# Two-layer transformer: differential attention, band pooling, cross-attention, feed-forward blocks and layer norms

A Trainium2 kernel in Tile, and a series of changes to it. Each change is traced through the code, then its result is given.

The kernel runs two layers over 512 tokens of width 1024, kept in four SBUF tiles `X`, with a mixer (differential attention or band pooling), a cross-attention to 256 memory rows and two feed-forward blocks in each layer. Most fp32 matmul operands are split into an F32R high part (ScalarE copy) and an F32R low part (VectorE subtraction), and `mm3` adds three TensorE products of these parts into a PSUM bank. Python generators interleave the blocks: `weave` advances a side generator whenever the main one has issued enough estimated matmul time. Weights arrive by DMA in `raw` tiles, are split into `wh` and `wl` slots, and share these slots in rotation by tag. Tile derives the semaphores from the accesses of each tile, and `issue_after` and `queue_behind` add order edges on one engine.

## The inputs

The reference program's inputs, by name, type and shape:

~~~text
x: float32 [1, 512, 1024]
mem: float32 [1, 256, 1024]
positions: int32 [1, 512]
ffn_w_in: float32 [2, 2, 1024, 5632]
ffn_w_out: float32 [2, 2, 2816, 1024]
ln_g: float32 [2, 4, 1024]
ln_b: float32 [2, 4, 1024]
da_w_qkv: float32 [1, 1024, 3072]
da_w_o: float32 [1, 1024, 1024]
da_lam_q: float32 [1, 2, 64]
da_lam_k: float32 [1, 2, 64]
da_subln_g: float32 [1, 128]
pool_w: float32 [1, 4, 256, 256]
pool_b: float32 [1, 4, 256]
pool_scale: float32 [1, 1024]
ret_w_qkvg: float32 [0, 1024, 6144]
ret_w_o: float32 [0, 2048, 1024]
xa_wq: float32 [2, 1024, 1024]
xa_wkv: float32 [2, 1024, 2048]
xa_wo: float32 [2, 1024, 1024]
~~~

## The kernel

This version passes the check below. Parts that the changes do not touch are left out, as marked.

~~~python
import math
from contextlib import ExitStack, contextmanager, nullcontext
import numpy as np
import concourse.bass as bass
import concourse.tile as tile
from concourse import mybir
F32 = mybir.dt.float32
F32R = mybir.dt.float32r
I32 = mybir.dt.int32
AF = mybir.ActivationFunctionType
ALU = mybir.AluOpType
AX = mybir.AxisListType
PSUM = bass.MemoryType.PSUM
P = 128
D = 1024
S = 512
NT = S // P
KC = D // P
DFF = 2816
FC = DFF // P
DEPTH = 2
MEM = 256
ALPHA = (2 * DEPTH) ** 0.25
EPS = 1e-5
DA_H = 8
DA_DK = 64
XA_H = 4
WINDOWS = (2, 4, 8, 16)
LAM_INIT = 0.8 - 0.6 * math.exp(-0.3 * 0)
NEG = -float(2.0**100)
BAND = P + 16
LEAD, GAP = 6000, 900
MAIN = (
    ("v", (0, 0)), ("v", (0, 2)), ("qk", 0), ("v", (1, 0)), ("qk", 1), ("v", (1, 2)),
    ("qk", 2), ("v", (2, 0)), ("qk", 3), ("v", (2, 2)),
    ("qk", 4), ("v", (3, 0)), ("qk", 5), ("v", (3, 2)), ("qk", 6),
    ("sums", 2), ("qk", 7), ("sums", 6),
)
W = dict(
    scores=5.8,
    turn=(1.0, 1.0, 1.2, 1.5),
    out=(0.8, 0.8, 1.2, 2.0),
    scale=0.8,
    last=1.0,
)
STEPS = (
    ("mix", 0), ("mix", 1), ("mix", 2), ("turn", 0), ("mix", 3), ("turn", 1), ("last", 0),
    ("out", 0), ("turn", 2), ("out", 1), ("turn", 3), ("out", 2), ("out", 3),
)
SC_ORDER = (0, 1, 2, 3)
HALVES = (slice(0, DA_DK), slice(DA_DK, P))
FFN_TURNS = (((0, 1, 2), ()), ((3, 4), (0, 1)), ((5, 6), (2, 3)), ((7, 8), (4, 5)), ((9, 10), (6, 7)))
FFN_LAST = (8, 9, 10)
GATES = {"xa": (1, 2)}
LAST = ((0, 0), (0, 1), (1, 0), (1, 1), (0, 2), (1, 2), (0, 3), (1, 3))
TURNS = ((1, 2), (0, 3))
APART, ROUND, LINE = {"ffn": 64, "da": 448, "pool": 64}, 512, 480
INV_FREQ_BITS = (
    0x3F800000, 0x3F3FF911, 0x3F0FF59A, 0x3ED7E89B, 0x3EA1E89B, 0x3E72D423, 0x3E361887, 0x3E088D77,
    0x3DCCCCCD, 0x3D99940D, 0x3D6655C2, 0x3D2CBA15, 0x3D0186E3, 0x3CC2434F, 0x3C91AD39, 0x3C5A7BF2,
# ... lines 61 to 63 left out
def _two_pi_pieces():
    two_pi = 2.0 * math.pi
    pieces, rest = [], two_pi
    for bits in (11, 11, 11):
        e = math.floor(math.log2(abs(rest)))
        unit = 2.0 ** (e - bits + 1)
        c = math.floor(rest / unit) * unit
        pieces.append(c)
        rest -= c
    pieces.append(rest)
    return pieces
def shape_constants():
    p = np.arange(P)
    ident = np.eye(P, dtype=np.float32)
    mask = np.where(p[None, :] > p[:, None], np.float32(NEG), np.float32(0.0)).astype(np.float32)
    quarter, half, e = (p // 32) % 2, (p // 16) % 2, p % 16
    inv = np.array(INV_FREQ_BITS, dtype=np.uint32).view(np.float32)
    rope = np.stack([inv[quarter * 16 + e], np.where(half == 0, -1.0, 1.0)], axis=1).astype(np.float32)
    band = np.zeros((P, 4, 2, BAND), np.float32)
    t = np.arange(BAND)
    for g, w in enumerate(WINDOWS):
        for first in (0, 1):
            cnt = np.minimum(t + 1, w) if first else np.full(BAND, w)
            inside = (t[None, :] >= p[:, None]) & (t[None, :] - p[:, None] < w)
            band[:, g, first, :] = inside * (np.float32(1.0) / cnt.astype(np.float32))[None, :]
            band[:, g, first, :P] -= ident
    return {"ident": ident, "mask": mask, "rope": rope, "band": band}
WAIT = object()
def drain(units):
    for _ in units:
        pass
def few(units, n):
    for _ in range(n):
        next(units, None)
class Trunk:
    def __init__(self, tc, a, out, upto=8):
        self.tc, self.nc, self.a, self.out, self.upto = tc, tc.nc, a, out, upto
        self.side, self.late, self.gates = [], [], []
        self.ln_next_gb, self.kv_bufs = None, 8
        self.apart = APART["ffn"]
    def warm(self, tile, bank, n):
        for _ in range(n):
            self.nc.tensor.matmul(bank, tile[:, :P], tile[:, P:], start=True, stop=True)
    def split(self, hi, lo, src):
        return (
            self.nc.scalar.copy(hi, src),
            self.nc.vector.tensor_sub(lo, src, hi.bitcast(F32)),
        )
    def split_scaled(self, hi, lo, src, scale):
        self.nc.scalar.activation(hi, src, AF.Copy, scale=scale)
        self.nc.vector.scalar_tensor_tensor(
            lo, src, scale, hi.bitcast(F32), ALU.mult, ALU.subtract
        )
    def act(self, tag, shape=(P, S), dtype=F32R):
        return self.phase[tag].tile(list(shape), dtype, tag=tag, name=tag, bufs=self.bufs[tag])
    def pair(self, tag, shape=(P, S)):
        return self.act(tag, shape), self.act(tag, shape)
    def pool(self, name, **k):
        return self.tc.tile_pool(name=name, bufs=1, reuse_waits="tile", **k)
    def pad(self, ctx, nbytes):
        if nbytes:
            pool = ctx.enter_context(self.pool("pad"))
            pool.tile([P, nbytes // 4], F32, tag="pad", name="pad")
    def to_x(self, ctx):
        self.pad(ctx, ROUND - self.apart)
    def to_w(self, ctx):
        self.pad(ctx, self.apart)
    @contextmanager
    def phase_pool(self, gain, spare, **bufs):
        self.gain, self.spare, self.bufs, self.phase = gain, spare, bufs, {}
        with ExitStack() as ctx:
            for t in bufs:
                if t == "_x":
                    self.to_x(ctx)
                elif t == "_w":
                    self.to_w(ctx)
                else:
                    self.phase[t] = self.stage.get(t) or ctx.enter_context(self.pool(t))
            yield
    @contextmanager
    def stage_pools(self, w, raw, order):
        with ExitStack() as ctx:
            self.stage = {}
            for n in order:
                if n == "wh" == order[0]:
                    self.to_w(ctx)
                if n == "mem":
                    self.to_x(ctx)
                self.stage[n] = ctx.enter_context(self.pool(n))
            self.banks = {n: ctx.enter_context(self.pool(n, space=PSUM)) for n in ("px", "py", "yz")}
            self.w_bufs, self.raw_bufs, self.aux_turn = w, raw, 0
            self.raw_rows = 2 if raw == dict(raw=4) else 4
            yield
    def raw_tile(self, shape, tag="raw"):
        return self.stage[tag].tile([P] + list(shape), F32, tag=tag, name=tag, bufs=self.raw_bufs[tag])
    def mm(self, name):
        return self.mmp.tile([P, S], F32, tag="mm", name=name)
    def aux(self, name, tag=None):
        if tag is None:
            tag = list(self.banks)[self.aux_turn % 3]
            self.aux_turn += 1
        return self.banks[tag].tile([P, S], F32, tag=tag, name=name, bufs=2)
    def small(self, tag, shape=(P, 2)):
        return self.smallp.tile(list(shape), F32, tag=tag, name=tag)
    def tmp(self, tag, shape=(P, S)):
        return self.act(tag, shape, F32)
    def mm3(self, out, w, x, start, stop, again=False):
        mm = self.nc.tensor.matmul
        self.first_mm = mm(out, w[0], x[0], start=start, stop=False, skip_group_check=again)
        mm(out, w[0], x[1], start=False, stop=False, skip_group_check=again)
        self.last_mm = mm(out, w[1], x[0], start=False, stop=stop, skip_group_check=again)
        return 3 * max(107, out.shape[-1] * 0.42)
    def weave(self, main, side, gap, lead=0):
        self.clock, credit, weight = 0, -lead, 1.0
        for ns in main:
            ns = ns or 0
            self.clock += ns
            credit += ns
            while credit >= gap * weight:
                credit -= gap * weight
                weight = next(side, WAIT)
                if weight is WAIT:
                    credit, weight = 0, 1.0
                weight = weight or 1.0
        self.clock = float("inf")
        drain(side)
    def raw(self, shape, src):
        t = self.raw_tile(shape)
        self.nc.sync.dma_start(t, src)
        return t
    def raw_cols(self, w, c0, width=256):
        raw = self.raw_tile((8, 256))
        self.last_load = self.nc.sync.dma_start(
            raw[:, :, :width], w[:, c0 : c0 + width].rearrange("(k p) n -> p k n", p=P)
        )
        return raw
    def split_weights(self, hi, lo, src):
        if not self.gates:
            return self.split(hi, lo, src)
        gate = self.gates.pop(0)
        act, dve = self.turned if gate == NT and not self.late else self.ends[min(gate, NT - 1)]
        with self.tc.issue_after(act.ins):
            self.nc.scalar.copy(hi, src)
        with self.tc.issue_after(dve.ins):
            self.nc.vector.tensor_sub(lo, src, hi.bitcast(F32))
    def hl(self, shape):
        return (
            self.stage["wh"].tile(shape, F32R, tag="wh", name="wh", bufs=self.w_bufs),
            self.stage["wl"].tile(shape, F32R, tag="wl", name="wl", bufs=self.w_bufs),
        )
    def cols(self, raw, j):
        w = self.hl([P, 8, P])
        self.split_weights(w[0], w[1], raw[:, :, j * P : (j + 1) * P])
        return w
    def cols_rope(self, c0, wait=False):
        nc = self.nc
        w = self.hl([P, 8, P])
        raw = self.raw_block(self.a["da_w_qkv"][0][:, c0 : c0 + P].rearrange("(k p) n -> p k n", p=P))
        src = raw.rearrange("p a b -> p (a b)").rearrange("p (c h q e) -> p c q h e", h=2, q=2, e=16)
        hi, lo = (t.rearrange("p k (m q h e) -> p (k m) q h e", m=2, q=2, h=2) for t in w)
        nc.scalar.copy(hi, src)
        with self.tc.issue_after(self.turned[1].ins) if wait else nullcontext():
            for q in range(2):
                self.last_low = nc.vector.tensor_sub(
                    lo[:, :, q], src[:, :, q], hi[:, :, q].bitcast(F32)
                )
        return w
    def wide(self, raw):
        got = []
        for j in range(0, 8, 4):
            t = self.hl([P, 4, 256])
            self.split_weights(t[0], t[1], raw[:, j : j + 4])
            got += [(t[0][:, i], t[1][:, i]) for i in range(4)]
        return got
    def rows(self, w, k0, kn, c0, homes=None):
        got = []
        for k in range(0, kn, self.raw_rows):
            n = min(self.raw_rows, kn - k)
            raw = self.raw_tile((self.raw_rows, S))
            r0 = (k0 + k) * P
            self.nc.sync.dma_start(
                raw[:, :n], w[r0 : r0 + n * P, c0 : c0 + S].rearrange("(k p) n -> p k n", p=P)
            )
            if homes:
                for j in range(n):
                    t = homes[k + j]()
                    self.split(t[0], t[1], raw[:, j])
                    got.append(t)
                continue
            for j in range(0, n, 2):
                t = self.hl([P, 2, S])
                self.split_weights(t[0], t[1], raw[:, j : j + 2])
                got += [(t[0][:, i], t[1][:, i]) for i in range(2)]
        return got
    def xs(self, k, t0=0, t1=S):
        h, j = divmod(k, 4)
        return self.xh[h][:, j, t0:t1], self.xl[h][:, j, t0:t1]
    def project(self, out, w, parts=((0, S),)):
        for t0, t1 in parts:
            for k in range(KC):
# ... lines 264 to 275 left out
    def begin_ln(self, layer, i, scale):
        self.ln_scale, self.ln_at = scale, (layer, i)
        self.ln_gb = self.load_gains(layer, i) if self.ln_next_gb is None else self.ln_next_gb
        self.ln_next_gb = None
        self.ends = []
        self.ln_next = ("pool" if layer else "da", "xa", "ffn", "ffn")[i]
        self.next_gates = GATES.get(self.ln_next, ())
        self.ln_sums = [
            self.smallp.tile([P, 2], F32, tag=f"sums{t}", name="sums", bufs=1) for t in range(NT)
        ]
        self.last_ln = layer * 4 + i + 1 == self.upto
        self.make_xt = not self.last_ln and self.ln_next != "pool"
        if self.make_xt:
            self.new_xt()
    def ln_add(self, t, half, scale, ps):
        X = self.X[t][:, half * S : (half + 1) * S]
# ... lines 292 to 322 left out
    def last_summed(self, c0, ps):
# ... lines 324 to 362 left out
        for y, c in zip(self.end_y, halves):
            nc.vector.scalar_tensor_tensor(X[:, c], y, e["var"], b[:, c], ALU.mult, ALU.add)
            nc.sync.dma_start(self.out[(NT - 1) * P :, c], X[:, c])
    def summed(self, half, t, scale, ps):
        self.ln_add(t, half, scale, ps)
        if self.late and (half, t) in TURNS:
            self.turn_late(len(self.late) - 1)
        if half:
            self.ln_token(t)
    def turn_late(self, wait=0):
        while self.late[wait:]:
            t = self.late.pop(0)
            for half in range(2):
                self.turn(t, half)
    def new_xt(self):
        self.xh = [self.xtp.tile([P, 4, S], F32R, tag="xh", name="xh") for _ in range(2)]
        self.xl = [self.xtp.tile([P, 4, S], F32R, tag="xl", name="xl") for _ in range(2)]
        self.factors = self.factor_views()
    def turn(self, t, half, tag="px"):
        bank = tag if "ra" in self.stage else self.turn_banks and self.turn_banks[half]
        pt = self.aux("pt", bank).rearrange("p (c n) -> p c n", c=4)
# ... lines 384 to 394 left out
    def queue_behind(self, ins, first):
        info = mybir.DependencyInfo(mybir.DependencyClass.NoSync, mybir.DependencyReason.DATA)
        self.tc.add_manual_dep(ins.ins, first.ins.name, info, reason="queue_behind")
    def behind(self):
        return self.tc.issue_after(self.last_mm.ins)
    @contextmanager
    def after(self, group):
        with ExitStack() as ctx:
            for i in group:
                ctx.enter_context(self.tc.issue_after(i.ins))
            yield
    def transpose4(self, pt, blocks):
        self.turns = [self.nc.tensor.transpose(pt[:, j], b, self.ident) for j, b in enumerate(blocks)]
        self.last_turn = self.turns[-1]
    def to_tokens(self, parts, w, k0, kn, first, last, scale, homes=(None, None), ready=None):
        nc = self.nc
        ws, sums = [None, None], []
        self.sum_begins, self.sum_ends = [], []
        ready = ready or kn
        for n, (half, t) in enumerate(LAST if last else sorted(LAST)):
            c = slice(half * S, (half + 1) * S)
            if t == 0:
                ws[half] = self.rows(w, k0, kn, half * S, homes[half])
            def some(ps, t, ks):
                o = slice(t * P, (t + 1) * P)
                for k in ks:
                    h = parts[k]
                    ns = self.mm3(ps, (h[0][:, o], h[1][:, o]), ws[half][k], k == 0, k == kn - 1, ready < kn)
                    if k == 0:
                        self.sum_begins.append(self.first_mm)
                    yield ns
            if n == 0 and ready < kn:
                out_turns = self.turns
                for tok in range(2):
                    sums.append(self.mm("ps"))
                    yield from some(sums[tok], tok, range(ready - tok))
                for turn in out_turns:
                    self.queue_behind(turn, self.last_mm)
                yield from some(sums[1], 1, (ready - 1,))
            if n < len(sums):
                ps = sums[n]
                yield from some(ps, t, range(ready, kn))
            else:
                ps = self.mm("ps")
                yield from some(ps, t, range(kn))
            self.sum_ends.append(self.last_mm)
            if last:
                self.summed(half, t, scale if first else 1.0, ps)
            else:
                X = self.X[t][:, c]
                nc.vector.scalar_tensor_tensor(
                    X, X, scale if first else 1.0, ps, ALU.mult, ALU.add
                )
                yield None
    def ffn(self, layer, j, ln, beside=()):
# ... lines 450 to 453 left out
        downs = {i: self.down(d, w_out, 2.0 * ALPHA if i == 1 else 1.0) for i, (_, d) in enumerate(FFN_TURNS) if d}
        def start(turn):
            ups = FFN_TURNS[turn][0]
            early = (2, 1, 1) if turn == 0 else (0, 0)
# ... lines 458 to 535 left out
    def factor_tiles(self):
        new = lambda: [self.act("xe", (P, 4, 2 * P)) for _ in range(3)]
        return self.factor_views() + list(zip(new(), new()))
    def second_factors(self):
        nc, F, H = self.nc, self.factors, 2 * P
        s1, a21, a11, a12 = (self.tmp("hb", (P, 4, H)) for i in range(4))
        s2 = self.tmp("sr", (P, 4, H))
        def sums():
            for r, (hi, lo) in zip((a11, a12), F):
                nc.vector.tensor_tensor(r, hi.bitcast(F32), lo.bitcast(F32), ALU.add)
        if self.begins is None:
            with self.tc.issue_after(self.second_split[1].ins):
                sums()
        def part(i, x, o=slice(0, H)):
            return self.split(F[i][0][:, :, o], F[i][1][:, :, o], x)
        for t in (2, 3):
# ... lines 552 to 580 left out
    def up(self, w, u, lane, early, between):
# ... lines 582 to 589 left out
        def more(t, *block):
            nc.gpsimd.dma_start(t, source(*block), accum_op=ALU.add)
        def operand(raw, *behind):
            v = self.hl([P, 4, H])
            with self.after([act for act, _ in behind]):
                hi = nc.scalar.copy(v[0], raw)
            with self.after([dve for _, dve in behind]):
                lo = nc.vector.tensor_sub(v[1], raw, v[0].bitcast(F32))
            splits.append((hi, lo))
            return v
        def product(ps, v, a, start=False, passes=False):
            if passes or between and start and a == 0:
                by_passes(ps, v, a)
                return
            x = self.factors[a]
            for j in range(2):
                o = slice(j * P, (j + 1) * P)
                for k in range(4):
                    self.mm3(
                        ps[:, j], (v[0][:, k, o], v[1][:, k, o]), (x[0][:, k], x[1][:, k]),
                        start and j == k == 0, j == 1 and k == 3, True,
                    )
# ... lines 612 to 643 left out
        if v2:
            self.second_split = splits[-1]
            yield
        if at_start and lane == 0:
            by_passes(x, v, 0, (1, 2))
        else:
            product(x, v, 0, True, third and at_start)
        p1 = sp()
        nc.scalar.copy(p1, x)
        yield
        y = bank(self.aux("y", yz))
        v2 = v2 or operand(rc, *((self.made_parts,) if third and at_start else ()))
        with self.behind() if at_start else nullcontext():
            if early > 1 and not at_start:
                wide = v2[0][:, :2].rearrange("p k n -> p (k n)")
                for _ in range(2):
                    nc.tensor.matmul(
                        y.rearrange("p j n -> p (j n)"), v2[0][:, 0, :P], wide, start=True, stop=True
                    )
            product(y, v2, 1, True, lane != 1 and at_start)
        hr = self.tmp("hr", (P, 2, S))
        h1, h2 = hr[:, :, :H], hr[:, :, H:]
        nc.vector.tensor_tensor(h1, y, p1, ALU.add)
# ... lines 667 to 733 left out
    def down(self, pairs, w, scale):
# ... lines 735 to 743 left out
        hs = [self.seven_of[u] for u in pairs]
        def operand(raw):
            t = self.hl([P, 2, S])
            self.split(t[0], t[1], raw)
            return [(t[0][:, i], t[1][:, i]) for i in range(2)]
        def more(t, x):
            nc.vector.tensor_tensor(t, t, x, ALU.add)
        def product(ps, b, a, ws, start=False):
            o = slice(b * P, (b + 1) * P)
            for k in range(2):
                h, l = hs[k][a]
                self.mm3(ps, (h[:, o], l[:, o]), ws[k], start and k == 0, k == 1, not start)
        started = set()
        def add(ps, t, half):
            X = self.X[t][:, half * S : (half + 1) * S]
# ... lines 759 to 762 left out
        B = range(2)
# ... lines 764 to 807 left out
    def plain_down(self, w, layer, j, ln, beside):
# ... lines 809 to 816 left out
        def operand(half, k):
            t = tiles[half][k]
            if half == 0:
                v = self.hl([P, 2, S])
            elif k < 2:
                v = self.pair("hb", (P, 2, S))
            else:
                v = [[self.act("ha") for c in range(2)] for _ in range(2)]
                for c in range(2):
                    self.split(v[0][c], v[1][c], t[:, c])
                ws[half].append(v)
                return
            self.split(v[0], v[1], t)
            ws[half].append([[x[:, c] for c in range(2)] for x in v])
        def product(ps, half, t, k, n=slice(0, S)):
            o = slice(t * P, (t + 1) * P)
            for c in range(2):
                h = [x[:, c, o] for x in self.seven_of[FFN_LAST[k]]]
                self.mm3(ps, h, [x[c][:, n] for x in ws[half][k]], k == c == 0, k == 2 and c == 1)
        operand(0, 0)
        yield
        sums = []
        for n, (half, t) in enumerate(LAST):
            if n == 2:
                if (layer, j) == (1, 0):
                    self.pool_bands()
                self.begin_ln(layer, ln, 2.0)
                for k in (1, 2):
                    operand(0, k)
                for tok in range(2):
                    for k in (1, 2):
                        product(sums[tok], 0, tok, k)
                    self.summed(0, tok, 1.0, sums[tok])
            ps = self.aux("ps", ("yz", "py")[n % 2])
            if n < 2:
                sums.append(ps)
                product(ps, half, t, 0)
                yield
                continue
            for k in range(3):
                if t == 0:
                    operand(half, k)
            if self.last_ln and t == NT - 1:
                parts = [(ps, slice(0, S))]
                if half:
                    parts = [(ps[:, : 2 * P], slice(0, 2 * P))]
                    parts.append((self.aux("ps", "yz")[:, : 2 * P], slice(2 * P, S)))
                for out, cols in parts:
                    for k in range(3):
                        product(out, half, t, k, cols)
# ... lines 867 to 875 left out
    def rope_tables(self):
# ... lines 877 to 882 left out
        V = nc.vector
# ... lines 884 to 887 left out
        M = float(1.5 * 2**23)
        def rounded(dst, src, by):
            V.tensor_scalar(dst, src, float(np.float32(by)), M, ALU.mult, ALU.add)
            yield
            V.tensor_scalar(dst, dst, M, None, ALU.subtract)
            yield
        def less(m, c):
            V.scalar_tensor_tensor(r, m, -c, r, ALU.mult, ALU.add)
# ... lines 896 to 923 left out
    def lam(self):
# ... lines 925 to 930 left out
        d = self.ropep.tile([P, 2], F32, name="lam_d")
        nc.vector.tensor_reduce(d, lq, AX.X, ALU.add)
        nc.scalar.activation(d, d, AF.Exp)
        n = self.ropep.tile([P, 1], F32, name="nlam")
        nc.vector.tensor_sub(n, d[:, 0:1], d[:, 1:2])
        nc.vector.tensor_scalar(n, n, LAM_INIT, -1.0, ALU.add, ALU.mult)
        return n
    def raw_block(self, src):
        raw = self.raw_tile((4, 256))
        home = raw.rearrange("p a b -> p (a b)").rearrange("p (k n) -> p k n", k=src.shape[1])
        self.nc.sync.dma_start(home, src)
        return raw
    def da_value_weights(self, h):
        c = 2 * D + h * P
        w = self.a["da_w_qkv"][0][:, c : c + 256].rearrange("(k p) n -> p k n", p=P)
        ws = []
        for j in range(0, KC, 4):
            t = self.hl([P, 4, 256])
            self.split_weights(t[0], t[1], self.raw_block(w[:, j : j + 4]))
            ws += [(t[0][:, i], t[1][:, i]) for i in range(4)]
        return ws
# ... lines 952 to 1100 left out
    def da_side(self):
        for h in range(DA_H):
            while h >= len(self.heads) or self.clock < self.heads[h][0] + LEAD:
                yield WAIT
            st = self.heads[h][1]
            self.da_scores(st, h and self.heads[h - 1][1])
            yield W["scores"]
            for step, i in STEPS:
                if step == "out":
                    while len(st["v"]) <= i:
                        yield WAIT
                if step == "last":
                    if h:
                        self.oT[h - 1] = self.da_turn_out(self.heads[h - 1][1])
                        yield W["last"]
                    continue
                getattr(self, "da_" + step)(st, i)
                if step != "mix":
                    yield W[step][i]
        self.da_scale(st)
        yield W["scale"]
        self.oT[h] = self.da_turn_out(st)
        yield W["last"]
    def diff_attention(self, layer, ln):
        self.mask = self.act("mask", (P, S), mybir.dt.bfloat16)
        self.nc.gpsimd.memset(self.mask[:, : S - P], 0.0)
        self.nc.gpsimd.tensor_copy(self.mask[:, S - P :], self.maskr)
        self.heads, self.oT = [], [None] * DA_H
        self.weave(self.da_main(), self.da_side(), GAP)
        self.begin_ln(layer, ln, 1.0)
        home = lambda tag: lambda: self.pair(tag)
        homes = [[home("qk")] * 4, [home("low"), home("low"), home("p"), home("p")]]
        self.turn_banks = "px", "py"
        drain(self.to_tokens(self.oT[4:], self.a["da_w_o"][0], 4, 4, False, True, ALPHA, homes, 3))
    def pool_bands(self):
        nc, L = self.nc, self.layerp
        braw = self.tmp("hb", (P, 4, 2, BAND))
        nc.sync.dma_start(braw, self.a["band"])
        self.bandh, self.bandf = (L.tile([P, 4, BAND], F32R, name=n) for n in ("bandh", "bandf"))
        self.bandl = L.tile([P, 4, 16], F32R, name="bandl")
        nc.scalar.copy(self.bandh, braw[:, :, 0])
        nc.scalar.copy(self.bandf, braw[:, :, 1])
        nc.vector.tensor_sub(
            self.bandl, braw[:, :, 1, :16], self.bandf[:, :, :16].bitcast(F32)
        )
# ... lines 1146 to 1150 left out
    def pool_bias(self):
        nc = self.nc
        rows, self.pool_rows = self.a["pool_b"].rearrange("l g c -> l (g c)"), []
        for half in range(2):
            c = slice(half * S, (half + 1) * S)
            sc, bs = self.tmp("p"), self.tmp("p")
            nc.sync.dma_start(sc, self.a["pool_scale"][:, c].to_broadcast([P, S]))
            nc.sync.dma_start(bs, rows[:, c].to_broadcast([P, S]))
            nc.scalar.mul(bs, bs, 1.0 / ALPHA)
            nc.gpsimd.tensor_tensor(bs, bs, sc, ALU.mult)
            self.pool_rows.append((sc, bs))
    def pool_weights(self):
        nc = self.nc
        for half, (sc, bs) in enumerate(self.pool_rows):
            for g in range(2):
                r = self.pool_w[:, 4 * half + 2 * g : 4 * half + 2 * g + 2]
                f = sc[:, None, g * 256 : (g + 1) * 256].to_broadcast([P, 2, 256])
                nc.vector.tensor_tensor(r, r, f, ALU.mult)
        for t in range(NT):
            for half, (sc, bs) in enumerate(self.pool_rows):
                x = self.X[t][:, half * S : (half + 1) * S]
                nc.gpsimd.tensor_tensor(x, x, bs, ALU.add)
    def pool_mixer(self, layer, ln):
        nc = self.nc
        bandh, bandf, bandl = self.bandh, self.bandf, self.bandl
        self.new_xt()
        xs = [[], []]
        for t in range(NT):
            for half in range(2):
                j = 2 * (t % 2) + half
                x = self.xh[t // 2][:, j], self.xl[t // 2][:, j]
                self.x_split = self.split(x[0], x[1], self.X[t][:, half * S : (half + 1) * S])
                xs[half].append(x)
        pooled = []
        mm = nc.tensor.matmul
        yield
        for c in range(KC):
            if c == 1:
                with self.tc.issue_after(split[1].ins):
                    self.pool_weights()
            g = c // 2
            half, o = c // 4, slice((c % 4) * P, (c % 4 + 1) * P)
            pp = self.aux("pp")
            with self.behind():
                for t in range(NT):
                    xh, xl = (x[:, o] for x in xs[half][t])
                    n = BAND if t < NT - 1 else P
                    out = pp[:, t * P : t * P + n]
                    m = (bandf if t == 0 else bandh)[:, g, :n]
                    mm(out, xh, m, start=t == 0, stop=False, skip_group_check=True)
                    if t == 0:
                        m0 = bandl[:, g]
                        mm(out[:, :16], xh, m0, start=False, stop=False, skip_group_check=True)
                    mm(out, xl, m, start=False, stop=t == NT - 1, skip_group_check=True)
            q = self.pair("pooled")
            split = self.split(q[0], q[1], pp)
            pooled.append(q)
            yield
        wg = self.wide(self.pool_w)
        self.begin_ln(layer, ln, 1.0)
        for t in range(NT):
            o = slice(t * P, (t + 1) * P)
            for half in range(2):
                ps = self.aux("ps")
                for j in range(2):
                    g = half * 2 + j
                    for k in range(2):
                        q = pooled[2 * g + k]
                        self.mm3(
                            ps[:, j * 256 : (j + 1) * 256],
                            (q[0][:, o], q[1][:, o]),
                            wg[2 * g + k],
                            k == 0,
                            k == 1,
                        )
                self.ln_add(t, half, ALPHA, ps)
                yield
            self.turn_late()
            with self.tc.high_priority() if t > 2 else nullcontext():
                self.ln_token(t)
    def load_memory(self, tag=None):
        nc = self.nc
        src = self.a["mem"][0].rearrange("(m p) (h d) -> p m h d", p=P, h=2)
        if tag:
            raw = [[self.tmp(tag) for h in range(2)] for m in range(2)]
            for m in range(2):
                for h in range(2):
                    nc.sync.dma_start(raw[m][h], src[:, m, h])
        else:
            t = self.xtp.tile([P, 2, 2, S], F32, tag="xh", name="memraw")
            nc.sync.dma_start(t, src)
            raw = [[t[:, m, h] for h in range(2)] for m in range(2)]
        chunks = range(0, KC, 2)
        home = lambda c: self.stage["late" if tag and c > 2 else "mem"]
        mem = lambda c, n: home(c).tile([P, 2, MEM], F32R, name=f"mem{c}{n}")
        tiles = {c: (mem(c, "h"), mem(c, "l")) for c in chunks}
        begins, ends = self.sum_begins, self.sum_ends
        place = {4: (2, "yz"), 6: (3, "yz"), 0: (None, "px"), 2: (None, "py")}
        self.mem_order = (4, 5, 6, 7, 0, 1, 2, 3) if tag else tuple(range(KC))
        self.memT = [None] * KC
        for c in (4, 6, 0, 2) if tag else chunks:
            n, bank = place[c] if tag else (None, None)
            pt = self.aux("pt", bank) if tag else self.aux("pt", "px") if c % 4 else self.mm("pt")
            pt = pt.rearrange("p (c m n) -> p c m n", c=2, m=2)
            if n is not None:
                where = self.tc.issue_after(ends[n].ins)
            else:
                where = nullcontext() if tag else self.tc.issue_after(self.amid.ins)
            with where:
                for i in range(2):
                    for m in range(2):
                        o = (c + i) % 4 * P
                        turned = self.nc.tensor.transpose(
                            pt[:, i, m], raw[m][c // 4][:, o : o + P], self.ident
                        )
            if n is not None:
                self.queue_behind(begins[n + 1], turned)
            t = tiles[c]
            self.split(t[0], t[1], pt.rearrange("p c m n -> p c (m n)"))
            self.memT[c : c + 2] = [(t[0][:, i], t[1][:, i]) for i in range(2)]
        if tag and LINE < 480:
            self.stage["mem"].tile([P, (480 - LINE) // 4], F32, name="mempad")
    def xa_kv(self, w, h):
        kt = self.keys.pop(0) if self.keys else (yield from self.xa_k(w, h))
        return kt, (yield from self.xa_v(w, h))
    def xa_k(self, w, h, raw=None, then=None, turn=True):
        rk = raw or self.raw_cols(w, h * 256)
        ps = self.mm("pk").rearrange("p (c n) -> p c n", c=2)
        for j in range(2):
            with self.tc.high_priority() if then else self.after(self.x_split if raw else ()):
                wk = self.cols(rk, j)
            if then and j == 1:
                then()
            for n, k in enumerate(self.mem_order):
                yield self.mm3(
                    ps[:, j], (wk[0][:, k], wk[1][:, k]), self.memT[k], n == 0, n == KC - 1
                )
        kt = self.kv_tiles((P, 2, MEM))
        if turn:
            self.turn_late()
        with nullcontext() if turn else self.tc.high_priority():
            self.split(kt[0], kt[1], ps)
        return kt
    def kv_tiles(self, shape):
        return tuple(
            self.kvp.tile(list(shape), F32R, tag="kv", name="kv", bufs=self.kv_bufs) for _ in range(2)
        )
# ... lines 1298 to 1365 left out
    def xa_main(self, layer):
        wq, wkv = self.a["xa_wq"][layer], self.a["xa_wkv"][layer]
        early = len(self.kv)
        for h in range(XA_H):
# ... lines 1370 to 1376 left out
            for p in ((0, 2 * P), (2 * P, S)) if self.late else ((0, S),):
                for c in range(2):
                    for k, ns in enumerate(self.project(ps[c], ws[c], (p,))):
                        yield ns
                        if c and k == 3:
                            self.turn_late()
                    if c == 0:
                        self.turn_late(max(len(self.late) - 1, 0))
            for c in range(2):
                q = self.pair("q")
                self.split_scaled(q[0], q[1], ps[c], (D // XA_H) ** -0.5)
                qs.append(q)
            self.heads.append((self.clock, (qs, kt, v)))
            if 0 < early and h + early < XA_H:
                self.kv.append((yield from self.xa_kv(wkv, h + early)))
        yield from self.to_tokens(self.oT, self.a["xa_wo"][layer], 0, 4, True, False, ALPHA)
    def xa_side(self):
        for h in range(XA_H):
            while h >= len(self.heads) or self.clock < self.heads[h][0] + 3000:
                yield WAIT
            yield from self.xa_head(*self.heads[h][1])
    def cross_attention(self, layer, ln):
        bufs = dict(q=8, _w=0, oT=10, gb=2) if layer == 0 else dict(q=8, oT=10, gb=2)
        if layer == 0:
            self.kv, self.keys = [], []
# ... lines 1402 to 1412 left out
        else:
            with self.later, self.phase_pool(("gb", "gb"), "p", pT=6, p=4, _x=0, **bufs):
                self.xa(layer, ln)
    def xa(self, layer, ln):
        self.heads, self.oT = [], []
        self.weave(self.xa_main(layer), self.xa_side(), 2500)
# ... lines 1419 to 1422 left out
    def run(self):
        tc, nc, a = self.tc, self.nc, self.a
        with ExitStack() as ctx:
            pool = lambda name, bufs, **k: ctx.enter_context(tc.tile_pool(name=name, bufs=bufs, **k))
            self.constp = pool("const", 1)
            self.tokp = pool("tok", 1)
            self.smallp = pool("small", 4)
            self.pad(ctx, (LINE - 160) % ROUND)
            self.xtp = pool("xt", 2)
            self.mmp = pool("mm", 2, space=PSUM)
            c = lambda shape, name, dt=F32: self.constp.tile(shape, dt, name=name)
            self.X = [self.tokp.tile([P, D], F32, name=f"X{t}") for t in range(NT)]
            def load_x(t, c=slice(0, D)):
                return nc.sync.dma_start(self.X[t][:, c], a["x"][0, t * P : (t + 1) * P, c])
            self.ident = c([P, P], "ident")
            nc.sync.dma_start(self.ident, a["ident"])
            load_half = lambda half: [load_x(t, slice(half * S, (half + 1) * S)) for t in range(2)]
            first = load_half(0)
            def second_half():
                info = mybir.DependencyInfo(mybir.DependencyClass.Sync, mybir.DependencyReason.DATA)
                self.tc.add_manual_dep(load_half(1)[0].ins, first[0].ins.name, info, reason="second_half")
# ... lines 1444 to 1453 left out
    def side_pool(self, name):
        self.side.append(self.pool(name, side="right"))
        return self.side[-1].__enter__()
    def close_side(self):
        self.side.pop().__exit__(None, None, None)
    def ffn_pools(self):
        self.apart = APART["ffn"]
        return self.stage_pools(4, dict(ra=4, rc=3), ("wh", "wl", "ra", "rc"))
    def other_pools(self, order=("wh", "wl", "raw"), raw=2):
        return self.stage_pools(5, dict(raw=raw), order)
    def ffn_phase(self, **more):
        bufs = dict(b1=1, b3=1, b2=1, b4=1, _x=0, xe=6, hb=4, sp=4, ha=4, sr=1, hr=3)
        return self.phase_pool(("hr", "sr"), "sp", **bufs, **more)
    def ffn_first(self, layer, ln):
        with self.ffn_pools():
            if layer == 0:
                self.ropep = self.side_pool("rope")
                with self.ffn_phase():
                    self.ffn(layer, 0, ln, self.da_constants())
            else:
                self.layerp = self.side_pool("pool")
                with self.ffn_phase():
                    self.ffn(layer, 0, ln)
    def ffn_second(self, layer, ln):
        with self.ffn_pools(), self.ffn_phase():
            self.ffn(layer, 1, ln)
    def mixer(self, layer, ln):
        self.apart = APART["pool" if layer else "da"]
        if layer == 0:
            bufs = dict(low=4, rt=2, a=4, p=8, o=2, qk=8, _x=0, v=4, _w=0, oT=11, mask=1)
            with self.other_pools(raw=4), self.phase_pool(("v", "v"), "rt", **bufs):
                self.diff_attention(layer, ln)
            self.close_side()
        else:
            self.later = ExitStack()
            self.later.enter_context(self.stage_pools(4, dict(raw=2), ("wh", "wl", "mem", "p", "raw")))
            self.to_w(self.later)
            self.kvp = self.later.enter_context(self.pool("kv"))
            bufs = dict(p=4, pw=1, gb=2, _x=0, pooled=16, sq=1)
            with self.phase_pool(("gb", "gb"), "sq", **bufs):
                side = self.pool_mixer(layer, ln)
                with self.tc.high_priority():
                    self.load_memory()
                w = self.a["xa_wkv"][layer]
                raws = [self.raw_cols(w, c) for c in (0, D)]
                self.pool_bias()
                next(side)
                self.kv, self.keys, self.kv_bufs = [], [], 10
                self.weave(self.early_kv(layer, ln, 2, raws), side, 850, 8500)
            self.close_side()
    def da_constants(self):
        nc, a = self.nc, self.a
        c = lambda shape, name, dt=F32: self.ropep.tile(shape, dt, name=name)
# ... lines 1507 to 1519 left out
_INS = [
# ... lines 1521 to 1524 left out
def kernel(**inputs):
# ... lines 1526 to 1531 left out
    for name, a in given.items():
        a = np.ascontiguousarray(a)
        arrays[f"in_{name}_dram"] = a
        aps[name] = nc.dram_tensor(
            f"in_{name}_dram", a.shape, mybir.dt.from_np(a.dtype), kind="ExternalInput"
        ).ap()
    out = nc.dram_tensor("out_0_dram", (1, S, D), F32, kind="ExternalOutput").ap()
# ... lines 1539 to 1543 left out
~~~

## The check

Each version is built for the chip and then run in the instruction-level simulator with its race detector on. The run must end, and the outputs must be finite and agree with the reference within bounds. A version can fail by a data race (a PSUM bank conflict among them), a semaphore race, a deadlock, NaN or inf, wrong values, a read of memory that it has not written, or a refusal by the build. The simulator fills memory that was never written with NaN and refuses most reads of bytes that still belong to an earlier tile. Tile gives a tile its slot at its first write; tiles of one tag take their slots in the order in which the code first writes them, while other ready work may be reordered; a deadlock over slots is found when the kernel is built.

## Change 1, to the kernel above

~~~diff
--- before.py
+++ after.py
@@ -37,7 +37,7 @@
     ("sums", 2), ("qk", 7), ("sums", 6),
 )
 W = dict(
-    scores=5.8,
+    scores=4.6,
     turn=(1.0, 1.0, 1.2, 1.5),
     out=(0.8, 0.8, 1.2, 2.0),
     scale=0.8,
@@ -78,7 +78,7 @@
     mask = np.where(p[None, :] > p[:, None], np.float32(NEG), np.float32(0.0)).astype(np.float32)
     quarter, half, e = (p // 32) % 2, (p // 16) % 2, p % 16
     inv = np.array(INV_FREQ_BITS, dtype=np.uint32).view(np.float32)
-    rope = np.stack([inv[quarter * 16 + e], np.where(half == 0, -1.0, 1.0)], axis=1).astype(np.float32)
+    rope = np.stack([inv[2 * e + quarter], np.where(half == 0, -1.0, 1.0)], axis=1).astype(np.float32)
     band = np.zeros((P, 4, 2, BAND), np.float32)
     t = np.arange(BAND)
     for g, w in enumerate(WINDOWS):
@@ -219,14 +219,11 @@
         nc = self.nc
         w = self.hl([P, 8, P])
         raw = self.raw_block(self.a["da_w_qkv"][0][:, c0 : c0 + P].rearrange("(k p) n -> p k n", p=P))
-        src = raw.rearrange("p a b -> p (a b)").rearrange("p (c h q e) -> p c q h e", h=2, q=2, e=16)
-        hi, lo = (t.rearrange("p k (m q h e) -> p (k m) q h e", m=2, q=2, h=2) for t in w)
+        src = raw.rearrange("p a b -> p (a b)").rearrange("p (c r q) -> p c q r", r=32, q=2)
+        hi, lo = (t.rearrange("p k (m q r) -> p (k m) q r", m=2, q=2) for t in w)
         nc.scalar.copy(hi, src)
         with self.tc.issue_after(self.turned[1].ins) if wait else nullcontext():
-            for q in range(2):
-                self.last_low = nc.vector.tensor_sub(
-                    lo[:, :, q], src[:, :, q], hi[:, :, q].bitcast(F32)
-                )
+            self.last_low = nc.vector.tensor_sub(lo, src, hi.bitcast(F32))
         return w
     def wide(self, raw):
         got = []
@@ -937,8 +934,7 @@
         return n
     def raw_block(self, src):
         raw = self.raw_tile((4, 256))
-        home = raw.rearrange("p a b -> p (a b)").rearrange("p (k n) -> p k n", k=src.shape[1])
-        self.nc.sync.dma_start(home, src)
+        self.nc.sync.dma_start(raw.rearrange("p a b -> p (a b)").rearrange("p (k n) -> p k n", k=src.shape[1]), src)
         return raw
     def da_value_weights(self, h):
         c = 2 * D + h * P
~~~

The change has cols_rope put even and odd columns of a head in separate 32-row groups, with one `tensor_sub` for the low part, re-indexes the `rope` frequencies, inlines a view and lowers `scores`. Two things are to be checked: whether `inv[2 * e + quarter]` is the frequency of the column that cols_rope puts on each partition, and whether `lo`, `src` and `hi` name the same elements in the single `tensor_sub`.

`raw_block` lays column n of chunk k at k*128+n, so `(c r q)` reads column 2r+q of a 64-wide head and `(m q r)` writes it at 32q+r. An output partition has quarter = q and r = 16*half+e, and holds column 32*half+2*e+quarter. The old lines gave column 32h+16q+e the entry `inv[quarter * 16 + e]`, its column modulo 32, with sign -1 below column 32. The new column modulo 32 is 2*e+quarter, it is below 32 exactly where half is 0, and columns d and d+32 still sit 16 partitions apart. The table matches.

In the `tensor_sub`, c counts 16, as (k m) does with 8*2. At (c, q, r) `src` reads 64c+2r+q, while `hi` and `lo` both address 64c+32q+r, where `nc.scalar.copy(hi, src)` put that column. The shape is 16 by 2 by 32, and the Trainium skill's page on DVE scalar operands describes the tensor-tensor layout as three 3-D patterns. `scores` only paces `weave`; da_side still yields `WAIT` until `st["v"]` is long enough.

Verdict: it passes the check.

Result: the version passed the check.

## Change 2, to the kernel above

This one passes the check and is taken as given; a later change starts from it.

~~~diff
--- before.py
+++ after.py
@@ -51,7 +51,7 @@
 HALVES = (slice(0, DA_DK), slice(DA_DK, P))
 FFN_TURNS = (((0, 1, 2), ()), ((3, 4), (0, 1)), ((5, 6), (2, 3)), ((7, 8), (4, 5)), ((9, 10), (6, 7)))
 FFN_LAST = (8, 9, 10)
-GATES = {"xa": (1, 2)}
+GATES = {"xa": (0, 1)}
 LAST = ((0, 0), (0, 1), (1, 0), (1, 1), (0, 2), (1, 2), (0, 3), (1, 3))
 TURNS = ((1, 2), (0, 3))
 APART, ROUND, LINE = {"ffn": 64, "da": 448, "pool": 64}, 512, 480
@@ -408,35 +408,40 @@
         self.last_turn = self.turns[-1]
     def to_tokens(self, parts, w, k0, kn, first, last, scale, homes=(None, None), ready=None):
         nc = self.nc
-        ws, sums = [None, None], []
+        ws, order = [None, None], LAST if last else sorted(LAST)
         self.sum_begins, self.sum_ends = [], []
-        ready = ready or kn
-        for n, (half, t) in enumerate(LAST if last else sorted(LAST)):
+        early = order[:3] if ready else ()
+        def weights(half):
+            if ws[half] is None:
+                ws[half] = self.rows(w, k0, kn, half * S, homes[half])
+        def some(ps, half, t, ks):
+            o = slice(t * P, (t + 1) * P)
+            for k in ks:
+                h = parts[k]
+                ns = self.mm3(
+                    ps, (h[0][:, o], h[1][:, o]), ws[half][k], k == 0, k == kn - 1, bool(early)
+                )
+                if k == 0:
+                    self.sum_begins.append(self.first_mm)
+                yield ns
+        if early:
+            out_turns = self.turns
+            sums = [self.mm("ps"), self.mm("ps"), self.aux("ps", "px")]
+            for n, (half, t) in enumerate(early):
+                weights(half)
+                yield from some(sums[n], half, t, range(ready - (n == 2)))
+            for turn in out_turns:
+                self.queue_behind(turn, self.last_mm)
+            yield from some(sums[2], *early[2], (ready - 1,))
+        for n, (half, t) in enumerate(order):
             c = slice(half * S, (half + 1) * S)
-            if t == 0:
-                ws[half] = self.rows(w, k0, kn, half * S, homes[half])
-            def some(ps, t, ks):
-                o = slice(t * P, (t + 1) * P)
-                for k in ks:
-                    h = parts[k]
-                    ns = self.mm3(ps, (h[0][:, o], h[1][:, o]), ws[half][k], k == 0, k == kn - 1, ready < kn)
-                    if k == 0:
-                        self.sum_begins.append(self.first_mm)
-                    yield ns
-            if n == 0 and ready < kn:
-                out_turns = self.turns
-                for tok in range(2):
-                    sums.append(self.mm("ps"))
-                    yield from some(sums[tok], tok, range(ready - tok))
-                for turn in out_turns:
-                    self.queue_behind(turn, self.last_mm)
-                yield from some(sums[1], 1, (ready - 1,))
-            if n < len(sums):
+            weights(half)
+            if n < len(early):
                 ps = sums[n]
-                yield from some(ps, t, range(ready, kn))
+                yield from some(ps, half, t, range(ready, kn))
             else:
                 ps = self.mm("ps")
-                yield from some(ps, t, range(kn))
+                yield from some(ps, half, t, range(kn))
             self.sum_ends.append(self.last_mm)
             if last:
                 self.summed(half, t, scale if first else 1.0, ps)
@@ -1129,7 +1134,8 @@
         self.weave(self.da_main(), self.da_side(), GAP)
         self.begin_ln(layer, ln, 1.0)
         home = lambda tag: lambda: self.pair(tag)
-        homes = [[home("qk")] * 4, [home("low"), home("low"), home("p"), home("p")]]
+        values = lambda: [t[:, i] for t in [self.act("v", (P, 2, S))] for i in range(2)]
+        homes = [[home("qk")] * 4, [home("low"), home("low"), values, values]]
         self.turn_banks = "px", "py"
         drain(self.to_tokens(self.oT[4:], self.a["da_w_o"][0], 4, 4, False, True, ALPHA, homes, 3))
     def pool_bands(self):
@@ -1245,7 +1251,7 @@
         mem = lambda c, n: home(c).tile([P, 2, MEM], F32R, name=f"mem{c}{n}")
         tiles = {c: (mem(c, "h"), mem(c, "l")) for c in chunks}
         begins, ends = self.sum_begins, self.sum_ends
-        place = {4: (2, "yz"), 6: (3, "yz"), 0: (None, "px"), 2: (None, "py")}
+        place = {4: (2, "yz"), 6: (3, "yz"), 0: (4, "yz"), 2: (5, "yz")}
         self.mem_order = (4, 5, 6, 7, 0, 1, 2, 3) if tag else tuple(range(KC))
         self.memT = [None] * KC
         for c in (4, 6, 0, 2) if tag else chunks:
@@ -1480,7 +1486,7 @@
     def mixer(self, layer, ln):
         self.apart = APART["pool" if layer else "da"]
         if layer == 0:
-            bufs = dict(low=4, rt=2, a=4, p=8, o=2, qk=8, _x=0, v=4, _w=0, oT=11, mask=1)
+            bufs = dict(low=4, rt=2, a=4, o=2, qk=8, _x=0, v=4, _w=0, oT=11, mask=1, p=8)
             with self.other_pools(raw=4), self.phase_pool(("v", "v"), "rt", **bufs):
                 self.diff_attention(layer, ln)
             self.close_side()
~~~

## Change 3, on top of change 2

~~~diff
--- before.py
+++ after.py
@@ -52,6 +52,7 @@
 FFN_TURNS = (((0, 1, 2), ()), ((3, 4), (0, 1)), ((5, 6), (2, 3)), ((7, 8), (4, 5)), ((9, 10), (6, 7)))
 FFN_LAST = (8, 9, 10)
 GATES = {"xa": (0, 1)}
+KEEP = 0
 LAST = ((0, 0), (0, 1), (1, 0), (1, 1), (0, 2), (1, 2), (0, 3), (1, 3))
 TURNS = ((1, 2), (0, 3))
 APART, ROUND, LINE = {"ffn": 64, "da": 448, "pool": 64}, 512, 480
@@ -657,7 +658,8 @@
         nc.scalar.copy(p1, x)
         yield
         y = bank(self.aux("y", yz))
-        v2 = v2 or operand(rc, *((self.made_parts,) if third and at_start else ()))
+        with self.tc.high_priority() if not v2 and not at_start else nullcontext():
+            v2 = v2 or operand(rc, *((self.made_parts,) if third and at_start else ()))
         with self.behind() if at_start else nullcontext():
             if early > 1 and not at_start:
                 wide = v2[0][:, :2].rearrange("p k n -> p (k n)")
@@ -1234,47 +1236,52 @@
             self.turn_late()
             with self.tc.high_priority() if t > 2 else nullcontext():
                 self.ln_token(t)
-    def load_memory(self, tag=None):
+    def keep_memory(self):
+        self.kept = {}
+        for c, pair in self.mem_tiles.items():
+            self.kept[c] = []
+            for t, n in zip(pair, "hl"):
+                home = self.dramp.tile([P, 2 * MEM], F32, name=f"kept{c}{n}")
+                self.nc.sync.dma_start(home, t.rearrange("p c n -> p (c n)").bitcast(F32))
+                self.kept[c].append(home)
+    def kept_memory(self):
+        self.mem_order, self.memT = tuple(range(KC)), []
+        for c in range(0, KC, 2):
+            pair = []
+            for n, home in zip("hl", self.kept[c]):
+                t = self.stage["mem"].tile([P, 2, MEM], F32R, name=f"mem{c}{n}")
+                self.nc.sync.dma_start(t.rearrange("p c n -> p (c n)").bitcast(F32), home)
+                pair.append(t)
+            self.memT += [(pair[0][:, i], pair[1][:, i]) for i in range(2)]
+    def load_memory(self, tag):
         nc = self.nc
         src = self.a["mem"][0].rearrange("(m p) (h d) -> p m h d", p=P, h=2)
-        if tag:
-            raw = [[self.tmp(tag) for h in range(2)] for m in range(2)]
-            for m in range(2):
-                for h in range(2):
-                    nc.sync.dma_start(raw[m][h], src[:, m, h])
-        else:
-            t = self.xtp.tile([P, 2, 2, S], F32, tag="xh", name="memraw")
-            nc.sync.dma_start(t, src)
-            raw = [[t[:, m, h] for h in range(2)] for m in range(2)]
+        raw = [[self.tmp(tag) for h in range(2)] for m in range(2)]
+        for m in range(2):
+            for h in range(2):
+                nc.sync.dma_start(raw[m][h], src[:, m, h])
         chunks = range(0, KC, 2)
-        home = lambda c: self.stage["late" if tag and c > 2 else "mem"]
+        home = lambda c: self.stage["late" if c > 2 else "mem"]
         mem = lambda c, n: home(c).tile([P, 2, MEM], F32R, name=f"mem{c}{n}")
-        tiles = {c: (mem(c, "h"), mem(c, "l")) for c in chunks}
+        self.mem_tiles = tiles = {c: (mem(c, "h"), mem(c, "l")) for c in chunks}
         begins, ends = self.sum_begins, self.sum_ends
-        place = {4: (2, "yz"), 6: (3, "yz"), 0: (4, "yz"), 2: (5, "yz")}
-        self.mem_order = (4, 5, 6, 7, 0, 1, 2, 3) if tag else tuple(range(KC))
+        place = {4: 2, 6: 3, 0: 4, 2: 5}
+        self.mem_order = (4, 5, 6, 7, 0, 1, 2, 3)
         self.memT = [None] * KC
-        for c in (4, 6, 0, 2) if tag else chunks:
-            n, bank = place[c] if tag else (None, None)
-            pt = self.aux("pt", bank) if tag else self.aux("pt", "px") if c % 4 else self.mm("pt")
-            pt = pt.rearrange("p (c m n) -> p c m n", c=2, m=2)
-            if n is not None:
-                where = self.tc.issue_after(ends[n].ins)
-            else:
-                where = nullcontext() if tag else self.tc.issue_after(self.amid.ins)
-            with where:
+        for c, n in place.items():
+            pt = self.aux("pt", "yz").rearrange("p (c m n) -> p c m n", c=2, m=2)
+            with self.tc.issue_after(ends[n].ins):
                 for i in range(2):
                     for m in range(2):
                         o = (c + i) % 4 * P
                         turned = self.nc.tensor.transpose(
                             pt[:, i, m], raw[m][c // 4][:, o : o + P], self.ident
                         )
-            if n is not None:
-                self.queue_behind(begins[n + 1], turned)
+            self.queue_behind(begins[n + 1], turned)
             t = tiles[c]
             self.split(t[0], t[1], pt.rearrange("p c m n -> p c (m n)"))
             self.memT[c : c + 2] = [(t[0][:, i], t[1][:, i]) for i in range(2)]
-        if tag and LINE < 480:
+        if LINE < 480:
             self.stage["mem"].tile([P, (480 - LINE) // 4], F32, name="mempad")
     def xa_kv(self, w, h):
         kt = self.keys.pop(0) if self.keys else (yield from self.xa_k(w, h))
@@ -1393,6 +1400,8 @@
                 self.split_scaled(q[0], q[1], ps[c], (D // XA_H) ** -0.5)
                 qs.append(q)
             self.heads.append((self.clock, (qs, kt, v)))
+            if layer == 0 and h == KEEP:
+                self.keep_memory()
             if 0 < early and h + early < XA_H:
                 self.kv.append((yield from self.xa_kv(wkv, h + early)))
         yield from self.to_tokens(self.oT, self.a["xa_wo"][layer], 0, 4, True, False, ALPHA)
@@ -1436,6 +1445,7 @@
             self.pad(ctx, (LINE - 160) % ROUND)
             self.xtp = pool("xt", 2)
             self.mmp = pool("mm", 2, space=PSUM)
+            self.dramp = pool("kept", 1, space=bass.MemoryType.DRAM)
             c = lambda shape, name, dt=F32: self.constp.tile(shape, dt, name=name)
             self.X = [self.tokp.tile([P, D], F32, name=f"X{t}") for t in range(NT)]
             def load_x(t, c=slice(0, D)):
@@ -1499,7 +1509,7 @@
             with self.phase_pool(("gb", "gb"), "sq", **bufs):
                 side = self.pool_mixer(layer, ln)
                 with self.tc.high_priority():
-                    self.load_memory()
+                    self.kept_memory()
                 w = self.a["xa_wkv"][layer]
                 raws = [self.raw_cols(w, c) for c in (0, D)]
                 self.pool_bias()
~~~

The change saves the split memory tiles to DRAM in layer 0, reloads them in layer 1 in place of fresh transposes, and raises the priority of one operand split in up. Two things are to be checked: whether `kept_memory` gives F32R matmuls complete, bit-identical tiles in the order of `mem_order`, and whether the high-priority `operand(rc)` can take its `wh` and `wl` slots without a deadlock.

`keep_memory` runs in layer 0 at h = 0, after load_memory's splits are coded, since head 0's keys read them. It stores eight tiles, keys 0, 2, 4, 6 by "h" and "l", each [128, 512]. Both directions use `bitcast(F32)`; the Trainium skill's DMA page says a float32r destination always casts, which only GpSimd's queue may do, so these sync copies move bits unchanged. Tile orders store after split, reload after store on the DRAM tile, and matmul after reload. `kept_memory` appends two entries for each c, so `memT[k]` is chunk k for `tuple(range(KC))`, in the same eight `mem` tiles as before.

`operand(rc)` takes one `wh` and one `wl` tile. Tiles of a tag are first written in code order, so priority cannot overtake an earlier `wh`; it only chooses among instructions that are already ready. The order in which the `wh` and `wl` tiles are first written stays that of the version it starts from. Dropping layer 1's transposes removes the order edge on `amid` and the waits for slots of `mm`, `px` and `xh`, and the new DMAs add edges only forward in the code, so a circle is not likely.

Verdict: it passes the check.

Result: the version passed the check.

## Change 4, to the kernel above

This one passes the check and is taken as given; later changes start from it.

~~~diff
--- before.py
+++ after.py
@@ -937,8 +937,7 @@
         return n
     def raw_block(self, src):
         raw = self.raw_tile((4, 256))
-        home = raw.rearrange("p a b -> p (a b)").rearrange("p (k n) -> p k n", k=src.shape[1])
-        self.nc.sync.dma_start(home, src)
+        self.nc.sync.dma_start(raw.rearrange("p a b -> p (a b)").rearrange("p (k n) -> p k n", k=src.shape[1]), src)
         return raw
     def da_value_weights(self, h):
         c = 2 * D + h * P
~~~

## Change 5, on top of change 4

~~~diff
--- before.py
+++ after.py
@@ -78,7 +78,7 @@
     mask = np.where(p[None, :] > p[:, None], np.float32(NEG), np.float32(0.0)).astype(np.float32)
     quarter, half, e = (p // 32) % 2, (p // 16) % 2, p % 16
     inv = np.array(INV_FREQ_BITS, dtype=np.uint32).view(np.float32)
-    rope = np.stack([inv[quarter * 16 + e], np.where(half == 0, -1.0, 1.0)], axis=1).astype(np.float32)
+    rope = np.stack([inv[2 * e + quarter], np.where(half == 0, -1.0, 1.0)], axis=1).astype(np.float32)
     band = np.zeros((P, 4, 2, BAND), np.float32)
     t = np.arange(BAND)
     for g, w in enumerate(WINDOWS):
~~~

The change sets the `rope` frequency index in shape_constants to `inv[2 * e + quarter]` and leaves cols_rope with its `(c h q e)` column order. Two things are to be checked: whether each partition's frequency in `rope` is that of the weight column which cols_rope puts there, and whether the two rows of each rotation pair carry one frequency and opposite signs.

In cols_rope the view `(c h q e)` reads column 32h+16q+e of a 64-wide head, and `(m q h e)` writes it at 32q+16h+e. A partition with quarter = q and half = h therefore holds column 32*half+16*quarter+e, whose frequency is the entry at the column modulo 32, 16*quarter+e. The changed line gives it `inv[2 * e + quarter]`. The two agree only where quarter is 0 and e is 0, or quarter is 1 and e is 15: 8 of 128 partitions. Partition 1 holds column 1 and needs `inv[1]` (0x3F3FF911, 0.75), but gets `inv[2]` (0x3F0FF59A, 0.56). Partition 32 holds column 16 and gets `inv[1]`.

The two rows of a pair are columns d and d+32, at p and p+16, and differ only in half. Neither e nor quarter depends on half, so the rows share one frequency, and `np.where(half == 0, -1.0, 1.0)` gives them opposite signs. Each pair is still rotated, but 60 of the 64 pairs by another pair's angle. The scores come out finite and wrong, and output 0 disagrees with the reference.

Verdict: it gives wrong values.

Result: the version gave wrong values.

~~~text
output 0 (1, 512, 1024): relative error 1.147e+00 (under 2e-2 is asked for); farthest at (0, 464, 755): -2.5420498847961426 for 3.4427719116210938
~~~
